# A change to a kernel

A Trainium2 kernel in raw Bass. Each change is traced through the code before it is run; then its result is given, and at the end why.

## The inputs

From the reference program:

~~~python
D_MODEL = 1024
BATCH = 1
SEQ = 256
DEPTH = 2
N_A = DEPTH // 2
N_B = DEPTH - N_A
LRU_WIDTH = D_MODEL
LRU_HEADS = 8
LRU_BLOCK = LRU_WIDTH // LRU_HEADS
LRU_CONV = 4
LRU_C = 8.0
N_HEADS = 8
HEAD_DIM = D_MODEL // N_HEADS
Q_BLOCK = 128
D_FF = 3 * D_MODEL
FFN_CONV = 3
DN_ALPHA = (2 * DEPTH) ** 0.25
DN_BETA = (8 * DEPTH) ** -0.25
LN_EPS = 1e-5
GRID_W = 64
CTX_LEN = 256
A_GROUPS = 4
A_GROUP_DIM = 128
A_WIDTH = A_GROUPS * A_GROUP_DIM
B_WIDTH = 512
CONV_WIDTH = 31
CONV_PAD = (CONV_WIDTH - 1) // 2
AB_IN = A_WIDTH + 2 * B_WIDTH
AB_MIX = A_WIDTH + B_WIDTH
C_HEADS = 4
C_KV_HEADS = 2
C_GROUP = C_HEADS // C_KV_HEADS
C_HEAD_DIM = 128
C_WIDTH = C_HEADS * C_HEAD_DIM
C_KV_WIDTH = C_KV_HEADS * C_HEAD_DIM
D_HEADS = 4
D_NOPE = 128
D_ROPE = 64
D_V = 128
Q_LORA = 384
KV_LORA = 256
D_WIDTH = D_HEADS * D_V
CD_IN = C_WIDTH + 2 * C_KV_WIDTH + Q_LORA + KV_LORA + D_ROPE
CD_MIX = C_WIDTH + D_WIDTH
ROPE_THETA = 10000.0
N_GROUPS = 4
EXPERTS_PER_GROUP = 8
TOP_K = 2
def setup_inputs(seed=0):
    out = dict(first_inputs(seed))
    for name, value in second_inputs(seed + 1).items():
        if name != "x":
            out[name + "_2"] = value
    return out
def setup_inputs(seed=0):
    import zlib
    import numpy as np
    out = dict(_drawn_inputs(seed))
    spreads = {}
    factors = {'lru_b_in': 3.617,
     'lru_conv_b': 4.266,
     'lru_b_gates': 8.0,
     'lru_b_out': 6.014,
     'ffn_conv_b': 6.565,
     'ctx_2': 3.014,
     'norm_mix_g_2': 3.889,
     'conv_b_2': 7.22,
     'conv_norm_g_2': 5.1,
     'q_norm_g_2': 8.0,
     'k_norm_g_2': 8.0,
     'cq_norm_g_2': 8.0,
     'ckv_norm_g_2': 8.0,
     'router_grp_b_2': 8.0,
     'router_exp_b_2': 5.64}
    for name, (base, spread) in spreads.items():
        noise = np.random.default_rng([zlib.crc32(name.encode()), seed]).standard_normal(out[name].shape)
        drawn = base * np.exp(spread * noise) if base else spread * noise
        out[name] = __import__('jax').numpy.asarray(drawn.astype(out[name].dtype))
    for name, factor in factors.items():
        out[name] = (out[name] * factor).astype(out[name].dtype)
    return out
~~~

## The kernel

This version passes the check below. Parts that the changes do not touch are left out, as marked.

~~~python
from contextlib import ExitStack
import numpy as np
import concourse.bass as bass
from concourse import mybir
ALU = mybir.AluOpType
ACT = mybir.ActivationFunctionType
AX = mybir.AxisListType
F32 = mybir.dt.float32
BF16 = mybir.dt.bfloat16
I32 = mybir.dt.int32
ds = bass.ds
P = 128
D = 1024
KT = D // P
S = 256
N2 = 2 * S
NH = 8
FF = 3 * D
CH = 512
NJ = FF // CH
MJ = CH // P
SLOTS = 8
MSLOTS = 6
MOD_SLOT = 7
PAIRS = 7
# ... lines 26 to 29 left out
B = 64
# ... lines 31 to 42 left out
VEC = {}
# ... lines 44 to 123 left out
        self.eng, self.sem, self.n, self.turn, self.per, self.start = eng, sem, 0, None, 0, 0
# ... lines 125 to 136 left out
        self.turn, self.per, self.start = turn, per, self.n
# ... lines 138 to 142 left out
def build(nc, a):
    ctx = ExitStack()
    with ctx:
# ... lines 146 to 151 left out
        ring = sb("ring", [P, MSLOTS + 2, KT * CH])
        X = sb("X", [P, KT, N2])
        H, S3 = (ring[:, MSLOTS + j, :].rearrange("p (k n) -> p k n", k=KT) for j in range(2))
        S1 = sb("S1", [P, KT, N2])
        S2 = sb("S2", [P, KT, N2])
# ... lines 157 to 159 left out
        modv = sb("modv", [P, 2, 48, 2])
        gsv = sb("gsv", [P, 4, KT, 2])
# ... lines 162 to 164 left out
        zb = sb("zb", [P, CH], BF16)
        rt = sb("rt", [P, 1024])
# ... lines 167 to 171 left out
        T = ctx.enter_context(nc.psum_tensor("T", [P, 8, 512], F32))
        def tabv(name, n, off=0, rows=P):
            return tab[0:rows, TAB[name] + off:TAB[name] + off + n]
        def vc(name, i=0, n=1):
            return vec[:, VEC[name] + i:VEC[name] + i + n]
        ident, ones = tabv("ident", P), tabv("ones", P)
        def flat(t):
            return t[:, :, :].rearrange("p a n -> p (a n)")
        def part(t, off, *dims):
            n = int(np.prod(dims))
            v = flat(t)[:, off:off + n]
            if len(dims) == 2:
                return v.rearrange("p (a b) -> p a b", a=dims[0])
            if len(dims) == 3:
                return v.rearrange("p (a b c) -> p a b c", a=dims[0], b=dims[1])
            return v
# ... lines 188 to 222 left out
        def slot(c, k=KT, n=CH):
            return ring[:, slot_of[c], 0:k * n].rearrange("p (k n) -> p k n", k=k)
        def mslot(s, k=KT, n=CH):
            return ring[:, s, 0:k * n].rearrange("p (k n) -> p k n", k=k)
        w_landed = sems("w_landed", SLOTS)
        full, free = sems("bank_full", 4), sems("bank_free", 4)
        u0, n_units = {}, 0
# ... lines 230 to 238 left out
        def bank(u, n=2 * S):
            return T[:, u % 4, 0:n]
        def pair(u):
            return T[:, u % 4, :].rearrange("p (a n) -> p a n", a=2)
        def take(pe, u):
            if u >= 4:
                pe.wait_ge(free[u % 4], u // 4)
        def got(eng, u):
            eng.wait_ge(full[u % 4], u // 4 + 1)
        def read(eng, u):
            eng.wait_ge(free[u % 4], u // 4 + 1)
# ... lines 250 to 284 left out
        n_sq, n_ms, n_std, n_nrm, h_ready = sem("n_sq"), sem("n_ms"), sem("n_std"), sem("n_nrm"), sem("h_ready")
# ... lines 286 to 294 left out
        r["landed"] = {m: sem(f"landed{m}") for m in range(2, MSLOTS)}
# ... lines 296 to 301 left out
        early_read, early_came = sem("early_read"), sems("early_came", 5)
# ... lines 303 to 332 left out
        Hx, Hc = part(H, 0, 8, S), part(H, 2048, 8, S)
# ... lines 334 to 336 left out
        hrow = part(S2, 0, 4, D)
        lgT, lgT_ctx = part(S1, 0, S)[0:36, :], part(S1, 0, S)[B:B + 36, :]
        row_sq = part(S1, 2048, 8, S)
# ... lines 340 to 346 stand in the diff
        cdsq = part(S3, 0, 4, 512)
        kn, vD = part(S3, 0, 4, 512), part(S3, 2048, 4, 512)
        pp, pt, oo = part(H, 0, 2, 512), part(H, 1024, 2, 512), part(H, 2048, 8, S)
# ... lines 350 to 353 left out
        def spare(c):
            if c == 0:
                return X[:, :, S:N2]
# ... lines 357 to 363 stand in the diff
            def released(c):
# ... lines 365 to 375 left out
                sp_.wait_ge(full[u % 4], u // 4 + 1)
            def static(c):
                if prev[c] is not None:
                    released(prev[c])
                src = chunks[c]
                k, n = src.shape[1], src.shape[2]
                sp_.dma_start(slot(c, k, n), src).then_inc(w_landed[slot_of[c]], 16)
            def ffn(l):
                base = c0[f"ffn{l}"]
                up, down, mw = a["ffn_w_up"][l], a["ffn_w_down"][l], a["mod_w"][l]
                up = up.rearrange("(k p) n -> p k n", p=P)
                mw = mw.rearrange("(k p) n -> p k n", p=P)
                down = down.rearrange("(f p) n -> p f n", p=P)
                def load(i, p, j):
                    src = (up[:, :, ds(i * (2 * CH) + p * CH, CH)], up[:, :, ds(i * (2 * CH) + (p * CH + FF), CH)],
# ... lines 391 to 420 left out
            def moe(l):
                weights = (a["exp_w_gate"], a["exp_w_up"], a["exp_w_down"])
                def load_parts(f0, f1, e, out, sem_):
                    src = weights[2][l][ds(e, 1)].rearrange("e (c p a) n -> p (e c) a n", c=2, p=P)
                    c = f0 // 2
                    sp_.dma_start(out, src[:, c, f0 - 2 * c:f1 - 2 * c, :]).then_inc(sem_, 16)
# ... lines 427 to 431 left out
                    sp_.dma_start(dst_, src).then_inc(r["landed"][m] if sem_ is None else sem_, 16)
# ... lines 433 to 463 left out
                def gate_up_at(e, at, sems_):
                    for j in range(2):
                        load(j, weights[j][l][ds(e, 1)], at + j, sems_[j])
# ... lines 467 to 500 left out
                def late_turn(i):
                    a0, b0 = expert_of(i, 0), expert_of(i, 1)
# ... lines 503 to 511 left out
                def down(i, s, e):
                    sp_.wait_ge(r["y_full"], 2 * i + (s + 1))
                    load(3 * s + 2, weights[2][l][ds(e, 1)])
# ... lines 515 to 517 left out
                tl = final_turn(sp_, l, t0)
# ... lines 519 to 524 left out
                with sp_.Fori(2, PAIRS) as q:
                    turn(t0 + 2 * q, MSLOTS, odd)
                    turn(t0 + 2 * q + 1, 0, even)
# ... lines 528 to 536 stand in the diff
            for j in range(4):
                sp_.dma_start(slot(0)[:, 2 * j:2 * j + 2, 0:half], chunks[0][:, 2 * j:2 * j + 2, 0:half])\
                    .then_inc(s_first[j], 16)
            sp_.dma_start(slot(0)[:, :, half:CH], chunks[0][:, :, half:CH]).then_inc(w_landed[0], 16)
# ... lines 541 to 546 left out
            for c in range(c0["in_ab"], c0["in_cd"]): static(c)
            moe(0)
# ... lines 549 to 555 stand in the diff
        @block.tensor
        def _(pe):
            def landed(c):
                pe.wait_ge(w_landed[slot_of[c]], 16 * nth[c])
            def dense(c, n_tiles, rhs, u, width, k_tiles=KT, n=CH, m0=0, ready=None, each=None):
                w = slot(c, k_tiles, n)
                per = 512 // width
                for m in range(n_tiles):
                    if m % per == 0:
                        take(pe, u + m // per)
                    for k in range(k_tiles):
                        if m == 0 and ready is not None:
# ... lines 568 to 575 stand in the diff
            def quarter_sums(x, n, start, stop, bank_=7):
                for q in range(4):
# ... lines 578 to 585 left out
            def keep_busy(n, bank_=5):
                for _ in range(n):
                    pe.matmul(T[:, bank_, :], zb[:, 0:P], zb[:, :], start=True, stop=True)
# ... lines 589 to 636 left out
                        def up(m):
                            pe.wait_ge(f_conv, i * 8 + (4 * p + 24 * l + m + 1))
                            for h, w in ((0, wa), (1, wb)):
                                if m == 1 and h == 1:
                                    pe.wait_ge(mod_out, i * 2 + (NJ * l + p + 1))
                                for k in range(KT):
                                    if p == 0 and m == 0 and h == 0:
                                        pe.wait_ge(x_ready, 16 * l + k + 1)
                                    ins = pe.matmul(T[:, 2 * (m % 2) + h, 0:S], w[:, k, m * P:(m + 1) * P],
                                                    x1[:, k, :], start=(k == 0), stop=(k == KT - 1))
                                ins.then_inc(f_full, 1)
# ... lines 648 to 654 left out
                        def down(m):
                            pe.wait_ge(g_ready, i * 8 + (4 * p + 24 * l + m + 3))
                            if m == 3:
                                strip_sums()
                            for d in range(KT):
                                ins = pe.matmul(T[:, 4 + d // 2, (d % 2) * S:(d % 2 + 1) * S], wd[:, m, d * P:(d + 1) * P],
                                                gT[:, m % 2, :], start=False, stop=False, skip_group_check=True)
                            ins.then_inc(g_used, 1)
# ... lines 663 to 673 left out
            def norm_sums(r, k_tiles=KT, n=N2, sq=S1, off=0):
                for k in range(k_tiles):
                    if k % 2 == 0:
                        pe.wait_ge(n_sq, nsq0[r] + k // 2 + 1)
                    ins = quarter_sums(sq[:, off + k, 0:n], n, k == 0, k == k_tiles - 1)
                ins.then_inc(n_ms, 1)
            def norm_spread(r, n=N2):
                pe.wait_ge(n_rs, r + 1)
                spread(n).then_inc(n_bc, 1)
            def norm(r, k_tiles=KT, n=N2, sq=S1, off=0):
                norm_sums(r, k_tiles, n, sq, off)
                keep_busy(6)
                norm_spread(r, n)
                keep_busy(6)
            def rows_turned(u, j, v):
# ... lines 689 to 693 left out
                ins.then_inc(full[(u + j) % 4], 1)
            def route(l):
                tt = TT[l]
                u = u0[f"lgT{l}"]
                take(pe, u)
                for v in range(tt // 2):
# ... lines 700 to 706 stand in the diff
                ins.then_inc(full[u % 4], 1)
                read(pe, u)
# ... lines 709 to 717 left out
                ins.then_inc(full[u % 4], 1)
# ... lines 719 to 725 left out
                pe.matmul(bank(u)[:, 0:tt * NE], tabv("before", P), rt[:, 0:tt * NE], start=True, stop=False,
                          skip_group_check=True)
# ... lines 728 to 751 left out
            def experts(l):
                t0 = first_turn(pe, l)
                if l == 0:
                    pe.sem_inc(r["m_full"], 2)
                    pe.sem_inc(r["y_full"], 2)
                def turn_tokens(i, k_sort=None):
                    pe.wait_ge(r["xT"], 2 * i + 1)
                    pe.wait_ge(r["oh"], i + 1)
                    for k in range(KT):
                        if k == k_sort:
                            sort_rows(l)
                        for t in range(TT[l]):
                            ins = pe.matmul(T[:, 6 + k // 4, (k % 4) * P:(k % 4 + 1) * P],
                                            hrow[:, t, k * P:(k + 1) * P], onehot[:, t, :],
                                            start=(t == 0), stop=(t == TT[l] - 1))
                    ins.then_inc(r["tr"], 1)
                def up(i, s, at, sems_, nth_, done="m_full", in_parts=False, came=None):
# ... lines 769 to 775 stand in the diff
                        for c in range(2):
                            ins = pe.matmul(T[c * B:(c + 1) * B, s, :].rearrange("p (g n) -> p g n", g=2),
                                            xgT[:, k, s * B:(s + 1) * B],
                                            w[:, :, k * CH + c * 256:k * CH + (c + 1) * 256],
                                            start=(k == 0), stop=(k == KT - 1))
                        if in_parts and k in (1, 3, 5):
                            ins.then_inc(early_read, 1)
                    ins.then_inc(r[done], 1)
                def up_small(i, j, at):
                    pe.wait_ge(r["xT"], 2 * i + 3)
# ... lines 786 to 793 left out
                def down_small(i, j):
# ... lines 795 to 797 left out
                    wd = mslot(3 * j + 2, MJ, D)
# ... lines 799 to 811 left out
                def down(i, s, elsewhere=False, home=0, last=True):
                    if elsewhere:
                        pe.sem_inc(r["landed"][3 * s + 2], 16)
                        pe.wait_ge(spare_landed, 32)
                    else:
                        pe.wait_ge(r["landed"][3 * s + 2], 16 * i + 16)
                    if home:
                        pe.wait_ge(part_landed[l], (32, 16)[l])
                    pe.wait_ge(r["m_act"], 2 * i + (s + 1))
                    pe.wait_ge(r["hT"], 2 * i + (s + 1))
                    wd = mslot(3 * s + 2, MJ, D)
                    for f in range(MJ):
                        off = (f % 2) * P + (f // 2) * B
                        for n in range(2):
                            out = T[n * B:(n + 1) * B, 4 + s, :]
                            w = (part_home[l] if f < home else wd)[:, f, n * 512:(n + 1) * 512]
                            if elsewhere:
                                at = 4 * (f % 2) + 2 * n
                                out, w = out.rearrange("p (a n) -> p a n", a=2), spare(f // 2)[:, at:at + 2, :]
                            ins = pe.matmul(out, hT[:, s, off:off + B], w, start=(f == 0), stop=(f == MJ - 1))
                    if last:
                        ins.then_inc(r["y_full"], 1)
                for j in range(4):
                    read(pe, u0[f"rows{l}"] + j)
                even, odd, second = r["a_even"][2 * l:2 * l + 2], r["a_odd"][2 * l:2 * l + 2], (r["landed"][3], r["landed"][4])
                turn_tokens(t0, k_sort=(3, 6)[l])
                sort_tables(l)
                up(t0, 0, 0, even, 1, in_parts=True)
# ... lines 840 to 846 stand in the diff
                    if first:
                        up(i, 1, at1, sems1, nth1, in_parts=True)
                    turn_tokens(i + 1)
                    if not first:
                        up(i, 1, at1, sems1, nth1, in_parts=not late, came=came[0])
# ... lines 852 to 855 left out
                    if not late:
                        up(i + 1, 0, at, sems_, nth_, in_parts=next_in_parts, came=came[1])
                    if not down_early:
                        down(i, 1, home=homes[1])
                    if late:
                        up(i + 1, 0, at, sems_, nth_)
                def mixed_turn(i, at, sems_, nth_, nth1, wide=True, wide_next=True, came=None):
# ... lines 863 to 868 left out
                    turn_tokens(i + 1)
# ... lines 870 to 876 stand in the diff
                        down_small(i, 0)
                    pe.wait_ge(r["hm"], 2 * i + 2)
                    hidden_small(1).then_inc(r["hT_full"], 1)
                    if wide_next:
                        up(i + 1, 0, at, sems_, nth_, done="a_up")
                        up_small(i + 1, 0, at)
                    else:
                        up(i + 1, 0, at, sems_, nth_, came=came)
# ... lines 885 to 896 left out
                for q in range(WIDE.start // 2, PAIRS):
# ... lines 898 to 942 stand in the diff
            for j in range(4):
# ... lines 944 to 948 left out
            ins.then_inc(full[u % 4], 1)
# ... lines 950 to 967 left out
            for j in range(2):
                landed(5 + j)
                dense(5 + j, 4, lambda k: kt8(hy, k), u0["lru_out"] + 2 * j, S,
                      ready=(hy_ready, 0) if j == 0 else None)
# ... lines 972 to 1117 left out
            pe.wait_ge(h_ready, 16)
# ... lines 1119 to 1123 left out
            norm_spread(3, n=S)
            turn(3)
# ... lines 1126 to 1143 stand in the diff
            u = u0["ss_qk"]
            pe.wait_ge(cd_sq, 1)
            for j in range(4):
                take(pe, u + j)
# ... lines 1148 to 1155 stand in the diff
                take(pe, u + j)
                rhs = qk[:, j, :] if j < 2 else qk[:, 2:4, 0:S]
                out = bank(u + j) if j < 2 else pair(u + j)
# ... lines 1159 to 1170 stand in the diff
            pe.wait_ge(cd_sq, 2)
            for k in range(3):
                ins = pe.matmul(bank(u, S), ones, part(S3, 2048, 3, S)[:, k, :], start=(k == 0), stop=(k == 2))
            ins.then_inc(full[u % 4], 1)
# ... lines 1175 to 1178 left out
            ins.then_inc(full[(u + 1) % 4], 1)
# ... lines 1180 to 1275 left out
            pe.wait_ge(so_o, 16)
            for j in range(2):
# ... lines 1278 to 1288 stand in the diff
            A = nc.scalar.activation
            def ln_squares(i):
# ... lines 1291 to 1294 left out
            def ln_root(i):
                act.wait_ge(ln_var, i + 1)
                A(std[:, 0, 0:S // 4], T[:, LN_VAR[i], 0:S // 4], ACT.Sqrt, scale=1.0 / D, bias=LN_EPS).then_inc(ln_std, 1)
            def ln_bias(i):
                for k in range(KT):
                    act.wait_ge(ln_nrm, 8 * i + k + 1)
                    A(x1[:, k, :], lns[:, k, :], ACT_F, bias=vc("ln_b", 8 * i + k)).then_inc(x_ready, 1)
# ... lines 1302 to 1305 left out
            def ffn(l):
                nc.scalar.preload_act_table(ACT.Gelu_apprx_tanh)
                with act.Fori(0, NJ // 2) as i:
                    for t, m in ((t, t % 4) for t in range(8)):
                        for h in range(2):
                            cw = 3 * 48 * l + 2 * 48 + 24 * h + t
                            cb = 48 * l + 24 * h + t
# ... lines 1313 to 1315 left out
                            A(hab[:, m % 2, h, :], T[:, 2 * (m % 2) + h, 0:S], ACT_F,
                              scale=vec[:, ds(i * 8 + (VEC["ffn_conv_w"] + cw), 1)],
                              bias=vec[:, ds(i * 8 + (VEC["ffn_conv_b"] + cb), 1)]).then_inc(f_id, 1)
                        act.wait_ge(f_gate, i * 8 + (24 * l + t + 1))
                        A(hab[:, m % 2, 0, :], hab[:, m % 2, 0, :], ACT.Gelu_apprx_tanh).then_inc(f_gelu, 1)
            def norm_squares(r, src, k_tiles=KT, n=N2, sq=S1, off=0, wait=None):
                for j in range(k_tiles // 2):
                    if wait is not None:
                        wait(2 * j + 1)
                    A(sq[:, off + 2 * j:off + 2 * j + 2, 0:n], src[:, 2 * j:2 * j + 2, 0:n],
                      ACT.Square).then_inc(n_sq, 1)
            def norm_root(r, k_tiles=KT, n=N2):
                act.wait_ge(n_ms, r + 1)
                A(std[:, 0, 0:n // 4], T[:, 7, 0:n // 4], ACT.Sqrt, scale=1.0 / (k_tiles * P), bias=RMS_EPS).then_inc(n_std, 1)
            def norm_shift(shift, n=N2, out=H, v0=0):
                l, w, q = shift
# ... lines 1332 to 1339 stand in the diff
                norm_squares(r, src, k_tiles, n, sq, off, wait)
                norm_root(r, k_tiles, n)
                if table is not None:
                    nc.scalar.preload_act_table(table)
                if shift is not None:
                    norm_shift(shift, n)
            def evac(u, out, n=512, rows=P, in_=None, scale=1.0, func=ACT_F, bias=0.0):
                got(act, u)
                A(out, bank(u, n)[0:rows, :] if in_ is None else in_, func, scale=scale, bias=bias)\
                    .then_inc(free[u % 4], 1)
# ... lines 1350 to 1359 left out
            def experts(l):
# ... lines 1361 to 1364 left out
                tl = t0 + ql
# ... lines 1366 to 1368 left out
                    act.sem_inc(r["m_act"], 2)
                act.wait_ge(r["zeroed"], 16 * 5)
                def gate(i, s):
                    act.wait_ge(r["m_full"], 2 * i + (s + 3))
                    A(sg[:, s, :], T[:, s, 0:256], ACT.Silu).then_inc(r["sg"], 1)
# ... lines 1374 to 1444 left out
                with act.Fori(2 * PAIRS, ql) as q:
# ... lines 1446 to 1448 left out
                    gate(t0 + q + 1, 0)
# ... lines 1450 to 1462 stand in the diff
                act.wait_ge(r["y_last"], 3 * l + 3)
                act.sem_inc(r["m_act"], 2)
# ... lines 1465 to 1470 left out
            A(sp[:, 1, :], sp[:, 0, :], ACT.Exp, scale=-1.0).then_inc(s_sp, 1)
            act.wait_ge(s_const, 16 * N_CONST)
            A(cs[:, :], vc("c", 0, 16), ACT.Sigmoid).then_inc(s_cs, 1)
# ... lines 1474 to 1576 left out
            norm(1, S3, 4, sq=S1, off=4, wait=lambda k: act.wait_ge(yc_ready, k + 1), table=ACT.Silu)
# ... lines 1578 to 1580 left out
            norm(2, X[:, :, S:N2], n=S, sq=row_sq, wait=lambda k: read(act, u0["out_ab"] + k // 2))
            norm_shift((0, 1, 1), n=S, v0=1)
            norm_squares(3, X, n=S, sq=row_sq, wait=lambda k: read(act, u0["out_ab"] + 4 + k // 2))
            norm_root(3, n=S)
            nc.scalar.preload_act_table(ACT.Exp)
# ... lines 1586 to 1592 stand in the diff
            for j in range(2):
                evac(u + 2 + j, qk[:, 2 + j, :])
# ... lines 1595 to 1619 left out
            def powers(n):
# ... lines 1621 to 1623 left out
                A(pp[:, n % 2, :], score(n), ACT.Exp, scale=soft_scale(n), bias=rt[:, 2 * n:2 * n + 1],
                  accum_out=rt[:, 64 + 2 * n:65 + 2 * n]).then_inc(so_e, 1)
            def heads_out(n):
                h, t = head(n)
                act.wait_ge(so_c, n + 1)
                A(oo[:, h, t * P:(t + 1) * P], T[:, 2 + n % 2, 0:P], ACT_F).then_inc(so_o, 1)
# ... lines 1630 to 1633 left out
            for n in range(16):
                if n + 2 < 16:
                    powers(n + 2)
# ... lines 1637 to 1646 stand in the diff
            V = nc.vector
            STT = V.scalar_tensor_tensor
# ... lines 1649 to 1668 left out
            def ffn(l):
# ... lines 1670 to 1778 left out
                per, turns = 2 * (4 * 2 + 30 + 2), NJ // 2 - 1
# ... lines 1780 to 1795 left out
            def norm_rs(r, n=N2):
                dve.wait_ge(n_std, r + 1)
                V.reciprocal(std[:, 1, 0:n // 4], std[:, 0, 0:n // 4]).then_inc(n_rs, 1)
            def norm(r, gain, n=N2, out=H):
                norm_rs(r, n)
                norm_scale(r, gain, n, out)
            def norm_scale(r, gain, n=N2, out=H, v0=0):
                dve.wait_ge(n_bc, r + 1)
# ... lines 1804 to 1811 stand in the diff
                    src = bank(u)[:, v * S:(v + 1) * S] if half_ is None else pair(u)[:, half_, :]
                    ins = STT(out=X[:, k, v * S:(v + 1) * S], in0=src, scalar=modv[:, l, which * 8 + k, v:v + 1],
# ... lines 1814 to 1816 left out
            def rows(l, turn, n):
                step = 4 // TT[l]
                for t in range(TT[l]):
# ... lines 1820 to 1822 left out
                    dve.wait_ge(r["oh_own"], (0 if turn is None else turn * 5) + (n + step * (t + 1)))
# ... lines 1824 to 1832 left out
            def route(l):
                tt = TT[l]
                if l == 0:
                    dve.sem_inc(r["xT"], 1)
                n = tt * NE
                v3 = lambda off, w: rt[:, off:off + tt * w].rearrange("p (t e) -> p t e", t=tt)
# ... lines 1839 to 1980 left out
            def experts(l):
# ... lines 1982 to 1991 left out
                    V.tensor_copy(hT[:, s, :], T[:, 2, 0:256]).then_inc(r["hT"], 1)
# ... lines 1993 to 2048 left out
                        V.tensor_copy(flat(hT)[:, 0:3 * P], T[:, 2, 0:3 * P]).then_inc(r["hT"], 1)
# ... lines 2050 to 2056 left out
                    V.tensor_copy(hT[:, 1, P:2 * P], T[:, 2, 3 * P:4 * P]).then_inc(r["hT"], 1)
# ... lines 2058 to 2066 left out
                for t in range(tt):
                    own(V.tensor_scalar(onehot[:, t, :], tabv("iota", P), rel[:, t:t + 1], rt[:, 740 + t:741 + t],
                                        ALU.is_equal, ALU.mult))
                    own(V.tensor_scalar(other, tabv("iota", P), rel[:, 4 + t:5 + t], rt[:, 744 + t:745 + t],
# ... lines 2071 to 2097 stand in the diff
            STT(out=sp[:, 0, :], in0=vc("lru_a", 0, 8), scalar=-1.0, in1=vc("lru_a", 0, 8), op0=ALU.mult, op1=ALU.max)\
                .then_inc(s_sp, 1)
# ... lines 2100 to 2275 left out
            u = u0["lgT0"]
            got(dve, u)
# ... lines 2278 to 2285 stand in the diff
                    op0=ALU.mult, op1=ALU.mult))
            STT(out=part(S1, 1024, 1024), in0=part(S1, 1024, 1024), scalar=vc("k_g"), in1=part(S3, 1024, 1024),
# ... lines 2288 to 2290 left out
            for j in range(3):
# ... lines 2292 to 2297 left out
                ins.then_inc(free[(u + j) % 4], 1)
# ... lines 2299 to 2367 left out
            for j in range(4):
                u = u0["out_cd"] + j
                got(dve, u)
# ... lines 2371 to 2381 stand in the diff
            for dst_, src in (
                (X[:, :, S:N2], a["ctxT"].rearrange("(k p) n -> p k n", p=P)),
# ... lines 2384 to 2386 left out
            ):
                pool.dma_start(dst_, src).then_inc(s_late, 16)
            pool.wait_ge(x_ready, 24)
            pool.memset(flat(S2)[:, 0:4 * 2 * (S + 2 * PADC)], 0.0).then_inc(u_zero, 1)
# ... lines 2391 to 2401 left out
            def moe(l):
# ... lines 2403 to 2424 left out
                        halves(q, 1, r["y_sc"][1 + q])
# ... lines 2426 to 2431 stand in the diff
                            .then_inc(r["cg"][t], 16)
# ... lines 2433 to 2435 left out
def kernel(**inputs):
# ... lines 2437 to 2441 left out
    def tiles(v):
# ... lines 2443 to 2468 left out
~~~

## The check

Each version is built for the chip and then run in the instruction-level simulator with its race detector on. The run must end, and the outputs must be finite and agree with the reference within bounds. A version can fail by a data race, a semaphore race, a deadlock, NaN or inf, wrong values, a read of memory that it has not written, or a refusal by the build. The simulator fills memory that was never written with NaN and refuses most reads of bytes that still belong to an earlier tile. The race detector takes semaphore waits and drains, with what follows from them, as order. Queue order serves between TensorE's matmuls and transposes, except in the row-tile case below; on another engine it does not order a compute instruction's write after an earlier compute instruction's read, whatever the distance. It also counts as data races, when nothing orders them, two engines on one PSUM bank and 32-partition quadrant, reads included; two matmuls from different row tiles of one tiling mode into one bank and quadrant; and two Pool instructions in which different Q7 cores both read or both write the same 16 partitions, the cores being counted from each operand's start partition. A wait on an engine's compute instruction covers its earlier compute instructions. Most reads of SBUF or PSUM bytes last written under another tensor's name are refused, padding included.

## Change 1, to the kernel above

~~~diff
--- before.py
+++ after.py
@@ -340,7 +340,10 @@
         yb = part(S1, 3072, 2, 512)
         xgT, sg, hm, hT = part(S1, 0, 8, P), part(S1, 1024, 2, 256), part(S1, 1536, 2, 256), part(S1, 2048, 2, 256)
         onehot = part(S1, 2560, 4, P)
-        gwT, y_last = part(S1, 0, 512), part(S1, 3072, D)
+        gwT, y_last = part(S2, 2048, 512), part(S1, 3072, D)
+        by_weight = part(S2, 2560, 8, P)
+        sum_sq = (part(S1, 1024, 8, S), part(S2, 0, 8, S))
+        H2 = part(H, 0, 2, 8, S)
         g0, g1 = part(H, 0, 4, D), part(S3, 0, 4, D)
         qk, vC, cq = part(S1, 0, 4, 512), part(S1, 2048, 4, 256), part(S1, 3072, 3, S)
         ckv, kr, qn, qr = part(S2, 0, 2, 512), part(S2, 1024, 512), part(S2, 1536, 4, S), part(S2, 2560, 2, S)
@@ -357,7 +360,10 @@
             return tab[:, TAB["dft_d"]:TAB["dft_d"] + 2 * D].rearrange("p (k n) -> p k n", n=S)
         part_home = (tabv("cos_l", D).rearrange("p (f n) -> p f n", f=1), part(S2, 2048, 2, D))
         TT = [NTOK[l] // P for l in range(2)]
-        nsq0 = [0, 4, 6, 10, 14, 18, 22]
+        nsq0 = [0, 4, 6, 10, 14, 18, 22, 26]
+        X_SUMS = (7, 6, 0, 3)
+        def x_sum(j):
+            return T[:, X_SUMS[j], :].rearrange("p (a n) -> p a n", a=2)
         ACT_F = ACT.Identity
         @block.sync
         def _(sp_):
@@ -528,9 +534,17 @@
                 with sp_.Fori(t0 + 2 * PAIRS, tl) as i:
                     late_turn(i)
                 a0, b0 = expert_of(tl, 0), expert_of(tl, 1)
-                gate_up_at(b0, 3, (r["landed"][3], r["landed"][4]))
                 down(tl, 0, a0)
-                down(tl, 1, b0)
+                for h in range(4):
+                    for j in range(2):
+                        src = weights[j][l][ds(b0, 1)].rearrange("e (p k) n -> p (e k) n", p=P)
+                        sp_.dma_start(mslot(3 + j)[:, 2 * h:2 * h + 2, :], src[:, 2 * h:2 * h + 2, :])\
+                            .then_inc(early_came[h], 16)
+                sp_.wait_ge(r["y_full"], 2 * tl + 2)
+                wd = mslot(5, MJ, D)
+                load_parts(0, 2, b0, wd[:, 0:2, :], early_came[4])
+                load_parts(2, 3, b0, wd[:, 2:3, :], early_came[4])
+                load_parts(3, 4, b0, wd[:, 3:4, :], r["landed"][5])
                 if l == 0:
                     sp_.wait_ge(r["y_full"], tl * 2 + 4)
             half = CH // 2
@@ -549,7 +563,7 @@
             for c in range(c0["in_cd"], len(chunks)): static(c)
             moe(1)
             for j in range(2):
-                sp_.wait_ge(n_nrm, 8 * 5 + 4 * j + 4)
+                sp_.wait_ge(n_nrm, 8 * 6 + 4 * j + 4)
                 sp_.dma_start(a["out"].rearrange("(k p) n -> p k n", p=P)[:, 4 * j:4 * j + 4, :],
                               H[:, 4 * j:4 * j + 4, 0:S]).then_inc(s_out, 16)
             sp_.wait_ge(s_out, 32)
@@ -568,8 +582,10 @@
                             pe.wait_ge(ready[0], ready[1] + k + 1)
                         if m == 0 and each is not None:
                             each(k)
-                        ins = pe.matmul(bank(u + m // per)[:, (m % per) * width:(m % per + 1) * width],
-                                        w[:, k, (m0 + m) * P:(m0 + m + 1) * P], rhs(k),
+                        out = bank(u + m // per)[:, (m % per) * width:(m % per + 1) * width]
+                        if width == N2:
+                            out = out.rearrange("p (a n) -> p a n", a=2)
+                        ins = pe.matmul(out, w[:, k, (m0 + m) * P:(m0 + m + 1) * P], rhs(k),
                                         start=(k == 0), stop=(k == k_tiles - 1))
                     if m % per == per - 1 or m == n_tiles - 1:
                         ins.then_inc(full[(u + m // per) % 4], 1)
@@ -700,7 +716,7 @@
                     pe.matmul(bank(u, S)[v * B:v * B + 36, :], rb[0:1, l, :], ones[0:1, 0:1].to_broadcast([1, S]),
                               start=True, stop=False)
                 for k in range(KT):
-                    pe.wait_ge(h_ready, 16 * (l + 1) + k + 1)
+                    pe.wait_ge(h_ready, 24 * l + 16 + k + 1)
                     for v in range(tt // 2):
                         ins = pe.matmul(bank(u, S)[v * B:v * B + 36, :], rw[:, l, k, :], H[:, k, v * S:(v + 1) * S],
                                         start=False, stop=(k == KT - 1))
@@ -769,7 +785,7 @@
                     for j in range(2):
                         pe.wait_ge(sems_[j], 16 * nth_)
                     if came is not None:
-                        pe.wait_ge(early_came[came], 96 * (l + 1))
+                        pe.wait_ge(early_came[came], 128 * l + 96)
                     pe.wait_ge(r["xT"], 2 * i + (s + 2))
                     w = ring[:, at:at + 2, :]
                     for k in range(KT):
@@ -840,7 +856,7 @@
                 pe.wait_ge(r["planned"], l + 1)
                 ql = final_turn(pe, l, 0)
                 tl = t0 + ql
-                in_front = (2 * PAIRS + 1) * l
+                in_front = 2 * PAIRS * l
                 def turn(i, at, sems_, nth_, at1, sems1, nth1, elsewhere=False, homes=(0, 0), late=False, first=False,
                          down_early=False, came=(None, None), next_in_parts=False):
                     turn_hidden(i, 0)
@@ -870,7 +886,7 @@
                     for j in range(2):
                         pe.wait_ge(second[j], 16 * nth1)
                     if not wide:
-                        pe.wait_ge(early_came[3], 96 * (l + 1))
+                        pe.wait_ge(early_came[3], 128 * l + 96)
                     up_small(i, 1, 3)
                     down(i, 0, last=not wide)
                     if wide:
@@ -898,45 +914,82 @@
                     mixed_pair(q, True, q < PAIRS - 1)
                 with pe.Fori(2 * PAIRS, ql) as q:
                     turn(t0 + q, 0, even, q - (PAIRS - 2), MSLOTS, odd, q - (PAIRS - 1), late=True)
+                def gathered_x(t, tiles):
+                    pe.wait_ge(r["cg"][t], 32 * (l + 1))
+                    for j in tiles:
+                        if t == 0:
+                            take(pe, u0[f"comb{l}"] + j)
+                        for i in range(2):
+                            weighed(t, 2 * j + i, x_sum(j)[:, i, :], t == 0 and i == 0)
                 keep_busy(4, 3)
                 turn_hidden(tl, 0)
-                up(tl, 1, 3, second, in_front + 2 * PAIRS + 1)
+                down(tl, 0)
                 pe.wait_ge(r["gw"], l + 1)
                 for t in range(TT[l]):
                     ins = pe.transpose(T[:, 3, t * P:(t + 1) * P], onehot[:, t, :], ident)
                 ins.then_inc(r["gw_full"], 1)
+                pe.wait_ge(r["xT"], 2 * tl + 3)
+                for h in range(4):
+                    pe.wait_ge(early_came[h], 128 * (l + 1))
+                    for k in (2 * h, 2 * h + 1):
+                        for c in range(2):
+                            ins = pe.matmul(T[c * B:(c + 1) * B, 1, :].rearrange("p (g n) -> p g n", g=2),
+                                            xgT[:, k, B:2 * B],
+                                            ring[:, 3:5, k * CH + c * 256:k * CH + (c + 1) * 256],
+                                            start=(k == 0), stop=(k == KT - 1))
+                    if h == 1:
+                        pe.wait_ge(r["gw_out"], l + 1)
+                        pe.wait_ge(r["cb"], l + 1)
+                        gathered_x(0, range(4))
+                ins.then_inc(r["m_full"], 1)
+                gathered_x(1, range(2))
                 turn_hidden(tl, 1)
-                down(tl, 0)
-                down(tl, 1)
-            def combine(l):
-                def gathered(v, k, out):
-                    for t in range(2):
-                        ins = pe.matmul(out[:, t * P:(t + 1) * P], g0[:, 2 * v + t, k * P:(k + 1) * P], ident,
-                                        start=False, stop=False, skip_group_check=True)
-                    return ins
-                def from_last(v, k, out, start):
-                    pe.wait_ge(r["y_last"], 3 * l + 2 + k // 4)
-                    return pe.matmul(out, y_last[:, k * P:(k + 1) * P], gwT[:, v * S:(v + 1) * S],
-                                     start=start, stop=False, skip_group_check=True)
-                pe.wait_ge(r["gw_out"], l + 1)
-                for v in range(TT[l] // 2):
-                    u = u0[f"comb{l}"] + 4 * v
-                    pe.wait_ge(r["cb"], 4 * l + 2 * v + 2)
-                    if v == 0:
-                        for j in range(2):
-                            take(pe, u + j)
-                            pe.matmul(bank(u + j), zb[:, 0:P], zb[:, :], start=True, stop=False, skip_group_check=True)
-                            for i in range(2):
-                                gathered(v, 2 * j + i, pair(u + j)[:, i, :])
+                gathered_x(1, range(2, 4))
+                pe.wait_ge(early_came[4], 128 * (l + 1))
+                pe.wait_ge(r["m_act"], 2 * tl + 2)
+                pe.wait_ge(r["hT"], 2 * tl + 2)
+                for f in range(MJ):
+                    if f == 3:
+                        pe.wait_ge(r["landed"][5], 16 * tl + 16)
+                    off = (f % 2) * P + (f // 2) * B
+                    for n in range(2):
+                        ins = pe.matmul(T[n * B:(n + 1) * B, 5, :], hT[:, 1, off:off + B],
+                                        mslot(5, MJ, D)[:, f, n * 512:(n + 1) * 512], start=(f == 0), stop=(f == MJ - 1))
+                ins.then_inc(r["y_full"], 1)
+            def weighed(t, k, out, start):
+                for j, rows in enumerate((g0, g1)):
+                    ins = pe.matmul(out[:, (t % 2) * P:(t % 2 + 1) * P], rows[:, t, k * P:(k + 1) * P],
+                                    by_weight[:, 2 * t + j, :], start=(start and j == 0), stop=False,
+                                    skip_group_check=True)
+                return ins
+            def from_last(l, v, k, out, start):
+                pe.wait_ge(r["y_last"], 3 * l + 2 + k // 4)
+                return pe.matmul(out, y_last[:, k * P:(k + 1) * P], gwT[:, v * S:(v + 1) * S],
+                                 start=start, stop=False, skip_group_check=True)
+            def combine_x(l):
+                u = u0[f"comb{l}"]
+                for j in range(4):
+                    for i in range(2):
+                        ins = from_last(l, 0, 2 * j + i, x_sum(j)[:, i, :], False)
+                    ins.then_inc(full[(u + j) % 4], 1)
+            def combine_ctx():
+                u = u0["comb0"]
+                for j in range(4):
+                    take(pe, u + 4 + j)
+                    if (u + j) % 4 in X_SUMS:
+                        read(pe, u + X_SUMS.index((u + j) % 4))
+                    for i in range(2):
+                        from_last(0, 1, 2 * j + i, pair(u + 4 + j)[:, i, :], i == 0)
+                norm_sums(4, n=S, sq=sum_sq[0])
+                keep_busy(3)
+                norm_spread(4, n=S)
+                for t in range(2, 4):
+                    pe.wait_ge(r["cg"][t], 32)
                     for j in range(4):
-                        if v > 0 or j >= 2:
-                            take(pe, u + j)
                         for i in range(2):
-                            out = pair(u + j)[:, i, :]
-                            ins = from_last(v, 2 * j + i, out, v > 0 or j >= 2)
-                            if v > 0 or j >= 2:
-                                ins = gathered(v, 2 * j + i, out)
-                        ins.then_inc(full[(u + j) % 4], 1)
+                            ins = weighed(t, 2 * j + i, pair(u + 4 + j)[:, i, :], False)
+                        if t == 3:
+                            ins.then_inc(full[(u + j) % 4], 1)
             pe.wait_ge(s_zero, 1)
             u = u0["lru_x"]
             pe.matmul(bank(u), zb[:, 0:P], zb[:, :], start=True, stop=False, skip_group_check=True)
@@ -1126,18 +1179,28 @@
             keep_busy(3)
             route(0)
             experts(0)
-            combine(0)
-            norm(4, sq=S2)
+            combine_x(0)
+            combine_ctx()
             u, c = u0["in_cd"], c0["in_cd"]
             landed(c)
-            dense(c, 4, lambda k: H[:, k, 0:S], u, S, ready=(h_ready, 24))
+            dense(c, 2, lambda k: Hx[:, k, :], u, S, ready=(h_ready, 24))
+            norm_sums(5, n=S, sq=sum_sq[1])
+            take(pe, u + 1)
+            for m in range(2, 4):
+                for k in range(KT):
+                    ins = pe.matmul(pair(u + 1)[:, m - 2, :], slot(c)[:, k, m * P:(m + 1) * P], Hx[:, k, :],
+                                    start=(k == 0), stop=(k == KT - 1))
+                if m == 2:
+                    pe.wait_ge(n_nrm, 8 * 3 + KT)
+                    norm_spread(5, n=S)
+            ins.then_inc(full[(u + 1) % 4], 1)
             landed(c + 1)
-            dense(c + 1, 2, lambda k: H[:, k, :], u + 2, N2)
+            dense(c + 1, 2, lambda k: H2[:, :, k, :], u + 2, N2, ready=(h_ready, 32))
             for t in range(4):
                 if t % 2 == 0:
                     take(pe, u + 4 + t // 2)
                 for k in range(KT):
-                    ins = pe.matmul(pair(u + 4 + t // 2)[:, t % 2, :], H[:, k, t * P:(t + 1) * P],
+                    ins = pe.matmul(pair(u + 4 + t // 2)[:, t % 2, :], H2[:, t // 2, k, t % 2 * P:(t % 2 + 1) * P],
                                     slot(c + 1)[:, k, 256:512], start=(k == 0), stop=(k == KT - 1))
                 if t % 2 == 1:
                     ins.then_inc(full[(u + 4 + t // 2) % 4], 1)
@@ -1148,8 +1211,8 @@
                 pe.matmul(bank(u + j), ones, cdsq[:, j, :], start=True, stop=True).then_inc(full[(u + j) % 4], 1)
             u = u0["in_cd2"]
             landed(c + 2)
-            dense(c + 2, 3, lambda k: H[:, k, 0:S], u, S)
-            dense(c + 2, 1, lambda k: H[:, k, :], u + 2, N2, m0=3)
+            dense(c + 2, 3, lambda k: Hx[:, k, :], u, S)
+            dense(c + 2, 1, lambda k: H2[:, :, k, :], u + 2, N2, m0=3)
             u = u0["rope_c"]
             pe.wait_ge(cd_qk, 1)
             for j in range(3):
@@ -1159,12 +1222,12 @@
                 pe.matmul(out, tabv("swap", P), rhs, start=True, stop=True).then_inc(full[(u + j) % 4], 1)
             u = u0["in_cd3"]
             landed(c + 3)
-            dense(c + 3, 1, lambda k: H[:, k, :], u, N2, n=192)
+            dense(c + 3, 1, lambda k: H2[:, :, k, :], u, N2, n=192)
             take(pe, u + 1)
             for k in range(KT // 2):
                 for g in range(2):
-                    ins = pe.matmul(bank(u + 1)[64 * g:64 * g + 64, :], slot(c + 3, KT, 192)[:, 4 * g + k, P:192],
-                                    H[:, 4 * g + k, :], start=(k == 0), stop=(k == KT // 2 - 1))
+                    ins = pe.matmul(pair(u + 1)[64 * g:64 * g + 64], slot(c + 3, KT, 192)[:, 4 * g + k, P:192],
+                                    H2[:, :, 4 * g + k, :], start=(k == 0), stop=(k == KT // 2 - 1))
             ins.then_inc(full[(u + 1) % 4], 1)
             u = u0["ss"]
             take(pe, u)
@@ -1278,11 +1341,11 @@
                 c = c0["out_cd"] + j
                 landed(c)
                 dense(c, 4, lambda k: kt8(oo, k), u0["out_cd"] + 2 * j, S)
-            norm(5, n=S)
+            norm(6, n=S)
             route(1)
             experts(1)
-            combine(1)
-            norm(6, n=S, sq=S2)
+            combine_x(1)
+            norm(7, n=S, sq=sum_sq[0])
         @block.scalar
         def _(act):
             own = Chain(act, act_own)
@@ -1332,8 +1395,8 @@
                 for k in range(KT):
                     act.wait_ge(n_nrm, 8 * q + k + 1)
                     for v in range(v0, v0 + n // S):
-                        ins = A(out[:, k, v * S:(v + 1) * S], out[:, k, v * S:(v + 1) * S], ACT_F,
-                                bias=modv[:, l, 24 * w + k, v:v + 1])
+                        h = out[:, k, v * S:(v + 1) * S] if out is not H2 else H2[:, v, k, :]
+                        ins = A(h, h, ACT_F, bias=modv[:, l, 24 * w + k, v:v + 1])
                     ins.then_inc(h_ready, 1)
             def norm(r, src, k_tiles=KT, n=N2, sq=S1, off=0, wait=None, shift=None, table=None):
                 nc.scalar.preload_act_table(ACT.Sqrt)
@@ -1450,13 +1513,13 @@
                 for s in range(2):
                     act.wait_ge(r["y_st"][2 * l + s], 32 * ql + 32)
                 act.sem_inc(r["y_all"], 1)
-                gate(tl, 1)
                 act.wait_ge(r["gw_full"], l + 1)
                 A(gwT[:, 0:TT[l] * P], T[:, 3, 0:TT[l] * P], ACT.Copy).then_inc(r["gw_out"], 1)
                 act.wait_ge(r["y_full"], 2 * tl + 3)
                 for n in range(2):
                     ins = A(y_last[0:B, n * 512:(n + 1) * 512], T[n * B:(n + 1) * B, 4, :], ACT.Copy)
                 ins.then_inc(r["y_last"], 1)
+                gate(tl, 1)
                 act.wait_ge(r["y_full"], 2 * tl + 4)
                 for n in range(2):
                     A(y_last[B:P, n * 512:(n + 1) * 512], T[n * B:(n + 1) * B, 5, :], ACT.Copy).then_inc(r["y_last"], 1)
@@ -1586,7 +1649,11 @@
             norm_shift((0, 1, 2), n=S)
             route(0)
             experts(0)
-            norm(4, X, sq=S2, wait=lambda k: read(act, u0["comb0"] + 4 + k // 2), shift=(1, 0, 3))
+            norm(4, X, n=S, sq=sum_sq[0], wait=lambda k: read(act, u0["comb0"] + k // 2))
+            norm_shift((1, 0, 3), n=S, out=H2)
+            norm_squares(5, X[:, :, S:N2], n=S, sq=sum_sq[1], wait=lambda k: read(act, u0["comb0"] + 4 + k // 2))
+            norm_root(5, n=S)
+            norm_shift((1, 0, 4), n=S, out=H2, v0=1)
             u = u0["in_cd"]
             for j in range(2):
                 evac(u + j, part(S1, 512 * j, 512))
@@ -1637,10 +1704,10 @@
                 if n >= 1:
                     heads_out(n - 1)
             heads_out(15)
-            norm(5, X, n=S, wait=lambda k: read(act, u0["out_cd"] + k // 2), shift=(1, 1, 4), table=ACT.Exp)
+            norm(6, X, n=S, wait=lambda k: read(act, u0["out_cd"] + k // 2), shift=(1, 1, 5), table=ACT.Exp)
             route(1)
             experts(1)
-            norm(6, X, n=S, sq=S2, wait=lambda k: read(act, u0["comb1"] + k // 2))
+            norm(7, X, n=S, sq=sum_sq[0], wait=lambda k: read(act, u0["comb1"] + k // 2))
         @block.vector
         def _(dve):
             own = Chain(dve, dve_own)
@@ -1804,8 +1871,8 @@
                 for k in range(KT):
                     for j in range(n // S):
                         v = v0 + j
-                        ins = STT(out=out[:, k, v * S:(v + 1) * S], in0=X[:, k, v * S:(v + 1) * S],
-                                  scalar=gain(k, v), in1=T[:, 6, j * S:(j + 1) * S], op0=ALU.mult, op1=ALU.mult)
+                        h = out[:, k, v * S:(v + 1) * S] if out is not H2 else H2[:, v, k, :]
+                        ins = STT(out=h, in0=X[:, k, v * S:(v + 1) * S], scalar=gain(k, v), in1=T[:, 6, j * S:(j + 1) * S], op0=ALU.mult, op1=ALU.mult)
                     ins.then_inc(n_nrm, 1)
             def add_gated(u, k, l, which, width, half_=None):
                 for v in range(width // S):
@@ -2071,27 +2138,23 @@
                                         ALU.is_equal, ALU.mult))
                     ins = V.tensor_tensor(onehot[:, t, :], onehot[:, t, :], other, ALU.add)
                 ins.then_inc(r["gw"], 1)
+                for t in range(tt):
+                    for j in range(2):
+                        ins = V.tensor_scalar(by_weight[:, 2 * t + j, :], ident, rt[:, 740 + 4 * j + t:741 + 4 * j + t],
+                                              None, ALU.mult)
+                ins.then_inc(r["cb"], 1)
                 gated(tl, 1)
                 hidden(tl, 1)
-            def combine(l):
-                tt = TT[l]
-                v3 = lambda off: rt[:, off:off + tt]
-                w1, w2 = v3(740), v3(744)
-                for t in range(tt):
-                    dve.wait_ge(r["cg"][t], 32 * (l + 1))
-                    own(V.tensor_scalar(g0[:, t, :], g0[:, t, :], w1[:, t:t + 1], None, ALU.mult))
-                    STT(out=g0[:, t, :], in0=g1[:, t, :], scalar=w2[:, t:t + 1], in1=g0[:, t, :],
-                        op0=ALU.mult, op1=ALU.add).then_inc(r["cb"], 1)
-                for v in range(tt // 2):
-                    for j in range(4):
-                        u = u0[f"comb{l}"] + 4 * v + j
-                        got(dve, u)
-                        for i in range(2):
-                            k = 2 * j + i
-                            ins = STT(out=X[:, k, v * S:(v + 1) * S], in0=pair(u)[:, i, :],
-                                      scalar=modv[:, l, 40 + k, v:v + 1], in1=X[:, k, v * S:(v + 1) * S],
-                                      op0=ALU.mult, op1=ALU.add)
-                        ins.then_inc(free[u % 4], 1)
+            def combine(l, v):
+                for j in range(4):
+                    u = u0[f"comb{l}"] + 4 * v + j
+                    got(dve, u)
+                    for i in range(2):
+                        k = 2 * j + i
+                        ins = STT(out=X[:, k, v * S:(v + 1) * S], in0=(pair(u) if v else x_sum(j))[:, i, :],
+                                  scalar=modv[:, l, 40 + k, v:v + 1], in1=X[:, k, v * S:(v + 1) * S],
+                                  op0=ALU.mult, op1=ALU.add)
+                    ins.then_inc(free[u % 4], 1)
             V.memset(zb[:, :], 0.0).then_inc(s_zero, 1)
             V.memset(modv[:, 1, :, :].rearrange("p c v -> p (c v)"), 0.0)
             dve.wait_ge(s_const, 16 * N_CONST)
@@ -2278,8 +2341,11 @@
             V.tensor_copy(lgT_ctx, T[B:B + 36, u % 4, 0:S]).then_inc(lg_ctx, 1)
             route(0)
             experts(0)
-            combine(0)
-            norm(4, lambda k, v: gsv[:, 2, k, v:v + 1])
+            combine(0, 0)
+            norm(4, lambda k, v: gsv[:, 2, k, v:v + 1], n=S, out=H2)
+            combine(0, 1)
+            norm_rs(5, n=S)
+            norm_scale(5, lambda k, v: gsv[:, 2, k, v:v + 1], n=S, out=H2, v0=1)
             read(dve, u0["ss_qk"] + 3)
             own(V.reciprocal(cdsq, cdsq))
             own(STT(out=part(S1, 0, 1024), in0=part(S1, 0, 1024), scalar=vc("q_g"), in1=part(S3, 0, 1024),
@@ -2371,11 +2437,11 @@
                 for h in range(2):
                     ins = add_gated(u, 2 * j + h, 1, 2, S, h)
                 ins.then_inc(free[u % 4], 1)
-            norm(5, lambda k, v: gsv[:, 3, k, v:v + 1], n=S)
+            norm(6, lambda k, v: gsv[:, 3, k, v:v + 1], n=S)
             route(1)
             experts(1)
-            combine(1)
-            norm(6, lambda k, v: vc("final_g", k), n=S)
+            combine(1, 0)
+            norm(7, lambda k, v: vc("final_g", k), n=S)
         @block.gpsimd
         def _(pool):
             pool.wait_ge(s_tab, 16)
@@ -2426,6 +2492,8 @@
                 pool.wait_ge(r["dest"], 2 * l + 2)
                 pool.wait_ge(r["y_all"], l + 1)
                 for t in range(tt):
+                    if t == 2:
+                        pool.wait_ge(early_came[4], 128)
                     for k in range(2):
                         pool.indirect_dma_start((g0, g1)[k][:, t, :], None, y_rows,
                                                 bass.IndirectOffsetOnAxis(ap=dst[:, t, k:k + 1], axis=0))\
~~~

### Trace

1. Hunks in order.
 - Layout: `gwT` moves to S2 2048..2559; new `by_weight` S2 2560..3583, `sum_sq` (S1 1024..3071, S2 0..2047), `H2` over H.
 - `nsq0` gains an entry; `X_SUMS` names banks 7, 6, 0, 3.
 - Sync: the last expert's gate/up weights come in four parts on `early_came[0..3]`, and its down weights in three on `early_came[4]` and `landed[5]`. The output wait moves to `8 * 6`.
 - Tensor: 3-D outputs in `dense`, the `h_ready` and `early_came` constants, `in_front`, a new last turn, `combine_x`/`combine_ctx`, norms 4..7, `H2` operands.
 - Scalar: `norm_shift` on `H2`, `gate(tl, 1)` moved later, norm 4 split into 4 and 5.
 - Vector: `by_weight` and `cb`, `combine(l, v)`, renumbered norms.
 - Pool: a wait before gather t = 2.

2. Are the `early_came` totals right? The old wait of `96 * (l + 1)` gives 96 a layer. `early_came[h]` gains 2 x 16 and `early_came[4]` gains 2 x 16, so each reaches 128 a layer. Layer 0 waits 96, then 128; layer 1 waits 224, then 256. These match `128 * l + 96` and `128 * (l + 1)`. The new increments sit behind `down(tl, 0, a0)`, which waits for `y_full` at 2tl+1. The call sites of the 96 waits are partly left out; the one under `if not wide` is in a mixed turn and precedes that turn's down. `landed[3]` and `landed[4]` lose one load a layer, and `in_front` falls from 15l to 14l. `landed[5]` still gets 16 for the turn.

3. Do the new loads overwrite weights in use? Slots 3 and 4 were last read by `up_small(i, 1, 3)`, issued before `down(i, 0)`. `y_full` starts at 2, so 2tl+1 means turn tl-1's first down is complete. Slot 5 waits for 2tl+2, after the second down. The parts (0,2), (2,3), (3,4) select c=0 a=0..1, c=1 a=0, c=1 a=1, which is correct for f=0..3. The gate/up row order `(p k)` would have to match the left-out loader; nothing printed contradicts it.

4. Can the last turn deadlock? PE: hidden(0), down(0), transposes, four parts with `gathered_x(0)` after h=1, `m_full`, `gathered_x(1, range(2))`, hidden(1), `gathered_x(1, range(2, 4))`, down(1). ACT: `y_all`, `gwT`, `y_last` from bank 4, then `gate(tl, 1)`. DVE: `gw`, `cb`, then `gated(tl, 1)`. The gather for t=0 needs `y_all`, which needs only earlier stores. Pool's `early_came[4] >= 128` before t=2 needs only turn tl-1's downs. PE waits for cg[0] and cg[1] here, not cg[2]. No cycle appears.

5. Are the PSUM banks free? Banks 7 and 6 held token transposes; PE waits for xT 2tl+3, when both halves are copied. Bank 0 held up(tl, 0), consumed before hidden(0). Bank 3 held the onehot transposes, and `gw_out` closes ACT's read. The gate in bank 1, the hidden transpose in bank 2 and the downs in 4 and 5 touch none of these. The Trainium skill's PSUM page says a first matmul clears the bits of the whole bank on the 32-partition quadrants it writes. Here `start` is only at t=0, i=0, rows 0, so i=1 and t=1 find clear bits and overwrite, while g1 and `from_last` add.

6. Does norm 4 collide with x sums? PE writes bank 7 only after `n_sq`, which follows ACT's read of comb0+0's free. Bank 6 is written by `norm_spread(4)`, after all four squares. `combine_ctx` takes u+4+j and, where the bank is 0 or 3, also reads the unit that holds `x_sum` there. Banks 1 and 2 are closed by the hT wait at 2tl+2. In the ctx banks `from_last` starts with i==0, and weighed t=2,3 add on set bits.

7. Who owns the SBUF? `hrow` fills S2; its last read is turn_tokens(tl), which precedes the xgT copies. DVE writes `by_weight` and ACT `gwT` after that. Layer 1's `part_home` ends at earlier downs. `sum_sq[0]` covers sg, hm, hT and onehot, all read before comb0's full, and stops at 3072, where `y_last` starts. `sum_sq[1]` ends at 2048, below `gwT`. H2's v=0 half is exactly g0 t=0,1, and its v=1 half t=2,3: the first is written after `n_bc` 5, the second after `n_bc` 6, each behind PE's last weighed reads. DVE writes all eight `by_weight` tiles, or four in layer 1, before `cb`.

8. Product check: `rows` transposed times ident*w gives each token's row scaled by its weight. rt 740+t and 744+t are the old w1 and w2. Off-diagonal zeros meet rows of the same gather, which the old ident matmul also consumed.

9. Norm counts: squares start at 14, 18, 22, 26. `n_nrm` q values are 3, 4, 5, 6; output waits for 52 and 56. `h_ready` is 24 before norm 4, 32 after it, 40 after norm 5; route(1) waits from 24+16=40. PE waits for n_nrm 32 before respreading bank 6, which closes DVE's norm 4 reads. Bank 7's reuse for sums 5 follows `n_rs` 5, hence ACT's root 4. `std[:, 1]` is rewritten only after DVE waited for `n_bc` 5.

10. Crossing norm 5: PE's dense(c, 2) needs unit comb0+4 freed by combine(0, 1). ACT squares 5 come after shift 4, which needs DVE norm 4 only. `take(u + 1)` needs comb0+5. ACT evacuates in_cd after shift 5, and PE's first take needing that is u+4. It advances.

11. Shapes: width N2 output becomes [P, 2, 256] against H2 [P, 2, 256] in every printed N2 call. Any other N2 call in the left-out lines cannot be checked. `pair(u + 1)[64g...]` keeps the two groups in different quadrants, so their starts do not clear each other. `out is not H2` compares the same object.

12. Forecast: no printed line leads to a failure. The riskiest new access is the x sums in banks 0 and 3, closed by `gw_out`, the hT waits and the extra `read` in `combine_ctx`. The residual risk lies in left-out callers of `dense` and the loader's row order. The version is expected to pass.

Verdict before the run: it passes the check (chance of passing: 79 in 100).

### Result

The version passed the check. It also gave the right result on a Trainium2 chip.

## Why change 1 passed

A near version deadlocked:

~~~text
DeadlockException: Deadlock detected!
simulate(): machine quiescent with 13 timeline(s) still parked — deadlock:
  Core 0: PE waits for SP, SP waits for PE.
  The program has branches, so an instruction said to be still to come may never run.
  Core 0: PE is stuck at I-6688 (EventSemaphore, just before kernel.py:793): landed3 (Sem232) is 240 and must be >= 256. SP I-1130 (DMACopy, kernel.py:487) would add 16, but comes 11 instructions after I-14406, where SP is stuck; 4 more instructions would add to it.
  Core 0: SP is stuck at I-14406 (FusedRegOps, just before kernel.py:487): early_read (Sem248) is 18 and must be >= 19. PE I-6695 (Matmult, kernel.py:793) would add 1, but comes 5 
~~~

From that version to this one:

~~~diff
--- before.py
+++ after.py
@@ -857,5 +857,5 @@
                 ql = final_turn(pe, l, 0)
                 tl = t0 + ql
-                in_front = (2 * PAIRS + 1) * l
+                in_front = 2 * PAIRS * l
                 def turn(i, at, sems_, nth_, at1, sems1, nth1, elsewhere=False, homes=(0, 0), late=False, first=False,
                          down_early=False, came=(None, None), next_in_parts=False):
~~~

The place easiest to break is a count that crosses layers. The old tail loaded `gate_up_at(b0, 3, (r["landed"][3], r["landed"][4]))`, and the tensor engine waited with `in_front + 2 * PAIRS + 1`. The new tail puts those weights on `early_came[h]` instead. With `PAIRS` = 7, each layer now gives `landed[3]` and `landed[4]` 14 loads rather than 15, so the base for layer 1 must be `in_front = 2 * PAIRS * l`, which is 14.

The near version kept `(2 * PAIRS + 1) * l` = 15. Its message says `landed3` is 240 and must be at least 256. That is 15 loads (14 from layer 0 and one from layer 1) against a wait for 16. With base 14 the same wait asks for 240. SP was meanwhile stuck on `early_read` at 18, needing 19, and a PE matmul behind that wait would have supplied the increment; this closed the cycle. The reading that this is layer 1's first such wait is likely: the call that passes the count is left out, but 14 + 1 and 15 + 1 fit both numbers.

The deciding rule comes from the code and the message: an absolute wait must not ask for more than the increments that can come before it passes.

The trace in hindsight. The forecast was right. Step 2 decided it: it noted that `landed[3]` and `landed[4]` lose one load a layer and that `in_front` falls from 15l to 14l. It did not work out the layer 1 wait, 240 with the new base against 256 with the old.

Step 9 is false in "route(1) waits from 24+16=40": 40 is the base, and `24 * l + 16 + k + 1` first waits for 41.

Steps 3, 7 and 11 rested partly on left-out lines: the loader's row order, the `xT` copies ahead of the new S2 writes, and other `N2` calls of `dense`. The pass settles these doubts for the checker, and the chip run gave the right result. The trace named no second fault.

To carry over. When a load or its wait moves to another semaphore in code repeated per layer, recount the increments each old semaphore gets in one layer and compare them with the base that later layers add to their absolute waits.
